# A change to a kernel

A Trainium2 kernel in Tile. Each change is traced through the code before it is run; then its result is given, and at the end why.

## The inputs

From the reference program:

~~~python
D_MODEL = 1024
BATCH = 1
SEQ = 256
DEPTH = 2
ATT_HEADS = 4
ATT_DIM = 64
ATT_QK = ATT_HEADS * 2 * ATT_DIM
ATT_WIDTH = ATT_HEADS * 2 * ATT_DIM
ROT_DIM = ATT_DIM // 4
ROPE_THETA = 500000.0
Q_BLOCK = 128
GDN_HEADS = 4
GDN_DK = 128
GDN_DV = 128
GDN_WIDTH = GDN_HEADS * GDN_DV
GDN_CONV_CH = 2 * GDN_HEADS * GDN_DK + GDN_WIDTH
CONV_K = 4
GDN_CHUNK = 64
IN_COLS = 2 * ATT_QK + ATT_WIDTH + GDN_CONV_CH + GDN_WIDTH + 2 * GDN_HEADS + 2 * D_MODEL
D_FF = 2816
N_EXPERTS = 8
TOP_K = 2
D_EXPERT = 3584
MOE_BLOCK = 256
NORM_EPS = 1e-6
MAX_POS_OFFSET = 4096
kernel_name = 'hybrid_diffattn_gdn_moe_block'
~~~

The reference program's inputs, by name, type and shape:

~~~text
x: float32 [1, 256, 1024]
positions: int32 [1, 256]
norm_mix_w: float32 [2, 1024]
w_in: float32 [2, 1024, 5640]
q_norm_w: float32 [2, 64]
k_norm_w: float32 [2, 64]
lam_vec: float32 [2, 4, 64]
subln_w: float32 [2, 128]
conv_w: float32 [2, 4, 1536]
a_log: float32 [2, 4]
dt_bias: float32 [2, 4]
gdn_norm_w: float32 [2, 128]
w_branch_a: float32 [2, 512, 1024]
w_branch_b: float32 [2, 512, 1024]
w_out: float32 [2, 1024, 1024]
norm_ffn_w: float32 [2, 1024]
ffn_w_gate_up: float32 [1, 1024, 5632]
ffn_w_down: float32 [1, 2816, 1024]
router_w: float32 [1, 1024, 8]
router_b: float32 [1, 8]
moe_w_gate_up: float32 [1, 8, 1024, 7168]
moe_w_down: float32 [1, 8, 3584, 1024]
~~~

## The kernel

This version passes the check below. Parts that the changes do not touch are left out, as marked.

~~~python
import math
from contextlib import ExitStack
import numpy as np
import concourse.bass as bass
import concourse.bacc as bacc
import concourse.tile as tile
from concourse import mybir
from concourse.bass_utils import run_bass_kernel_spmd
F32 = mybir.dt.float32
F32R = mybir.dt.float32r
I32 = mybir.dt.int32
AF = mybir.ActivationFunctionType
ALU = mybir.AluOpType
AX = mybir.AxisListType
P = 128
S = 256
NB = S // P
D = 1024
KD = D // P
# ... lines 20 to 31 left out
D_EXP = 3584
# ... lines 33 to 36 left out
K_TRI, K_IOTA, K_JLT, K_ROPE, K_TOK, K_KEPT = 0, 256, 384, 448, 456, 460
# ... lines 38 to 41 left out
HALF = P // 2
def few(q):
    return RANKS[q] >= 5
def shape_constants():
# ... lines 46 to 54 left out
    c[:, K_TOK:K_TOK + 4] = np.arange(P)[:, None] + np.array([0, P, S, 0])
    c[:, K_POS:K_POS + 8] = RANKS
    c[:, K_POS + 8:K_POS + 16] = [HALF if few(i) else P for i in range(N_EXP)]
# ... lines 58 to 61 left out
    for i, b in enumerate(LEVELS):
# ... lines 63 to 65 left out
class Even:
    def __init__(self, pool, small):
        self.pool, self.small = pool, small
    def tile(self, shape, dtype, past=0, **kw):
        n = math.prod(shape[1:])
        if past:
            return self.pool.tile([shape[0], n + 128], dtype, **kw)[:, past:past + n].rearrange("p (a b) -> p a b", a=shape[1])
        return (self.small if n % 64 else self.pool).tile(shape, dtype, **kw)
def build(ctx, tc, nc, A, out, upto=99):
    whp = hp = None
    PSUM = bass.MemoryType.PSUM
    cp = Even(ctx.enter_context(tc.tile_pool(name="cp", bufs=1)), ctx.enter_context(tc.tile_pool(name="cs", bufs=1)))
    rawp = ctx.enter_context(tc.tile_pool(name="rawp", bufs=NRAW))
    cb = ctx.enter_context(tc.tile_pool(name="cb", bufs=1))
    V, T, G, SC = nc.vector, nc.tensor, nc.gpsimd, nc.scalar
    x = cp.tile([P, NB, D], F32, name="x")
# ... lines 82 to 85 left out
    K = cp.tile([P, K_KEPT], F32, name="K")
    tri = K[:, K_TRI:K_TRI + 256]
    ones = K[:, K_TRI + 128:K_TRI + 256]
# ... lines 89 to 94 left out
    def psb(shape, name):
        return pp.tile(shape, F32, tag="b", bufs=3, name=name)
    def psc(shape, name, which=None):
        if which is None:
# ... lines 99 to 103 left out
    posi = cp.tile([P, NB], I32, name="posi")
    row = cp.tile([P, R_LV], F32, name="row")
    def late_constants():
        nc.sync.dma_start(K, A["consts"][:, 0:K_KEPT])
# ... lines 108 to 123 left out
    def split(raw_ap, shape, name):
        h = whp.tile(shape, F32R, tag="wh", name=f"wh_{name}")
        lo = whp.tile(shape, F32R, tag="wl", name=f"wl_{name}")
        n = shape[1] // pieces[0]
        for i in range(pieces[0]):
            q = slice(i * n, (i + 1) * n)
            SC.copy(h[:, q], raw_ap[:, q])
            V.tensor_tensor(lo[:, q], raw_ap[:, q], h[:, q], op=ALU.subtract)
        return h, lo
    def block(tag, name, shape=(P, UNIT), dtype=F32):
        return cb.tile(list(shape), dtype, tag=tag, name=name)
    ring, nraw, halves = [None] * NRAW, [0], [2]
    def load(src):
# ... lines 137 to 139 left out
        if tag is None:
            raw = rawp.tile([P, UNIT], F32, tag="raw", name=name)
# ... lines 142 to 148 left out
    class Parts:
# ... lines 150 to 154 left out
        def __init__(self, pool, l):
            self.pool, self.turns = pool, {}
            self.blocks = {f"c{i}": block(f"c{i}", f"blk{l}{i}") for i in range(8)}
        def tile(self, shape, dtype, name, tag=None, **kw):
            tag = tag or name
            if tag not in self.PLACES:
                return self.pool.tile(shape, dtype, name=name, tag=tag, **kw)
            i = self.turns.get(tag, 0)
            self.turns[tag] = i + 1
            where, o = self.PLACES[tag][i % len(self.PLACES[tag])]
            v = self.blocks[where][0:shape[0], o:o + math.prod(shape[1:])]
            dims = "abcd"[:len(shape) - 1]
            return v.rearrange(f"p ({' '.join(dims)}) -> p {' '.join(dims)}", **dict(zip(dims, shape[1:])))
    def weight_cols(w, u0, nk, name):
        subs = []
        for u in range(nk // 4):
            raw = load(w[u0 + u]).rearrange("p (k n) -> p k n", k=4)
            for s in range(2):
                h, lo = split(raw[:, 2 * s:2 * s + 2, :], [P, 2, 512], f"{name}_{u}_{s}")
                subs.append((4 * u + 2 * s, h, lo))
        return subs
    def weight_rows(w, u, name):
        raw = load(w[u]).rearrange("p (k n) -> p k n", k=2)
        return [split(raw[:, s, :], [P, D], f"{name}_{s}") for s in range(2)]
    class Stream:
# ... lines 180 to 183 left out
        def load_to(self, n):
            while len(self.raws) < min(n, len(self.units)):
                c, u = self.units[len(self.raws)]
                self.raws.append(load(c["w"][c["u0"] + u]).rearrange("p (k n) -> p k n", k=4))
        def split_to(self, n):
            while len(self.subs) < min(n, 2 * len(self.units)):
# ... lines 190 to 193 left out
                self.subs.append(split(raw, [P, 2, 512], f"{c['name']}_{u}_{i % 2}"))
        def run(self, done, now):
            i = 0
            for c in self.chunks:
                while c["need"] is not None and (c["need"] not in done or now[0] < done[c["need"]]):
# ... lines 199 to 201 left out
                if c["held"]:
# ... lines 203 to 213 left out
                for s in range(0 if c["held"] else nk // 2):
# ... lines 215 to 217 left out
                    for t in range(4):
                        if tok:
# ... lines 220 to 222 left out
                            first, last = k == 0, k == nk - 1
                            mm(o, ah[:, k, bs], wh[:, t // 2, :], first, False)
                            mm(o, ah[:, k, bs], wl[:, t // 2, :], False, False)
                            mm(o, al[:, k, bs], wh[:, t // 2, :], False, last)
                        else:
                            o = ps[t // 2][:, t % 2, :]
                            q = slice(t * P, (t + 1) * P)
                            for kk in range(2):
                                k = 2 * s + kk
                                first, last = k == 0, k == nk - 1
                                mm(o, wh[:, kk, q], ah[:, k, :], first and t % 2 == 0, False)
# ... lines 234 to 238 left out
    def interleave(chains, stream):
# ... lines 240 to 242 left out
        while live or fill is not None:
            for st in live:
                if st[2] is not None and st[2] in done:
                    st[1], st[2] = done[st[2]], None
                if st[2] is None and st[1] <= now[0]:
                    try:
                        r = next(st[0])
                    except StopIteration:
                        live.remove(st)
                        break
                    if isinstance(r, str):
                        st[2] = r
                    else:
                        now[0] += r[0]
                        st[1] = now[0] + r[1]
                    break
            else:
                if fill is not None:
                    try:
                        r = next(fill)
# ... lines 263 to 265 left out
                    now[0] += 0.2 if r is None else r
                else:
                    now[0] += 0.2
    def mm(o, lhsT, rhs, start, stop):
        T.matmul(o, lhsT, rhs, start=start, stop=stop)
    def wstat(subs, act, nt, ps, nk):
        ah, al = act
        for k0, wh, wl in subs:
            for t in range(nt):
                o = ps[t // 2][:, t % 2, :]
                cs_ = slice(t * P, (t + 1) * P)
                for kk in range(2):
                    k = k0 + kk
                    first, last = k == 0, k == nk - 1
                    mm(o, wh[:, kk, cs_], ah[:, k, :], first and t % 2 == 0, False)
# ... lines 281 to 284 left out
        V.tensor_scalar(a, src, scale, eps, op0=ALU.mult, op1=ALU.add)
# ... lines 286 to 293 left out
    def norm_scale(pool, tag, bufs):
# ... lines 295 to 301 left out
        V.scalar_tensor_tensor(a, ss[:, :, 0], D * EPS, ss[:, :, 1], op0=ALU.add, op1=ALU.add)
# ... lines 303 to 305 left out
    def turn_x(kp):
        ps = psb([P, 2, S], "pnt")
# ... lines 308 to 312 left out
    def turned(pool, w, name, past=0):
        if past:
            both = pool.tile([P, 2 * KD, S], F32R, past=past, tag="hh", name=f"hh_{name}")
            hh, hl = both[:, 0:KD, :], both[:, KD:2 * KD, :]
# ... lines 317 to 319 left out
        for kp in range(KD // 2):
# ... lines 321 to 324 left out
            for i in range(2):
                k = 2 * kp + i
                V.scalar_tensor_tensor(hl[:, k, :], ps[:, i, :], w[:, k:k + 1], hh[:, k, :], op0=ALU.mult, op1=ALU.subtract)
        return hh, hl
    def scales(pool):
        r = norm_scale(pool, "cs", 2)
        rc = pool.tile([P, NB], F32, name="rc")
        V.tensor_scalar(rc, r, math.sqrt(D), None, op0=ALU.mult)
# ... lines 333 to 346 left out
    def attention_constants(mp):
# ... lines 348 to 353 left out
        V.tensor_reduce(ls, lp.rearrange("p l a d -> p (l a) d"), axis=AX.X, op=ALU.add)
        SC.activation(ls, ls, AF.Exp)
        lsv = ls.rearrange("p (l a) -> p l a", a=2)
        V.tensor_tensor(nlam, lsv[:, :, 1], lsv[:, :, 0], op=ALU.subtract)
        for l in range(DEPTH):
            lam_init = 0.8 - 0.6 * math.exp(-0.3 * l)
            V.tensor_scalar(nlam[:, l:l + 1], nlam[:, l:l + 1], lam_init, None, op0=ALU.subtract)
        posf = cp.tile([P, NB], F32, name="posf")
        V.tensor_copy(posf, posi)
        inv = K[:, K_ROPE:K_ROPE + 8]
# ... lines 364 to 367 left out
        c1 = 6.28125
        c2 = float(np.float32(np.round((TWO_PI - c1) * 2.0 ** 21) / 2.0 ** 21))
        c3 = float(np.float32(TWO_PI - c1 - c2))
        MAGIC = 12582912.0
        for i, (off, add) in enumerate(((0.25, math.pi / 2), (0.0, 0.0))):
            n = cp.tile([P, NB, 8], F32, name=f"n{i}")
            V.tensor_scalar(n, ang, 1.0 / TWO_PI, off, op0=ALU.mult, op1=ALU.add)
            V.tensor_scalar(n, n, MAGIC, None, op0=ALU.add)
            V.tensor_scalar(n, n, MAGIC, None, op0=ALU.subtract)
# ... lines 377 to 384 left out
    def mixer(l, mp):
# ... lines 386 to 409 left out
        def conv(c, dst):
            def evict(ps):
                for i in range(2):
                    acc = mp.tile([P, 2, S], F32, tag="cv", bufs=2, name="cacc")
                    src = mp.tile([P, 2, S], F32, tag="cs", bufs=2, name="csrc")
                    V.tensor_tensor(src, ps[i], rB, op=ALU.mult)
                    for j in range(2):
                        t = 4 * c + 2 * i + j
                        SC.activation(acc[:, j, :], src[:, j, :], AF.Copy, scale=cw[:, 3, t:t + 1])
                        for sh in range(1, 4):
                            V.scalar_tensor_tensor(acc[:, j, sh:], src[:, j, :S - sh], cw[:, 3 - sh, t:t + 1],
                                                   acc[:, j, sh:], op0=ALU.mult, op1=ALU.add)
                    d = dst[:, 2 * i:2 * i + 2, :]
                    SC.activation(d, acc, AF.Tanh)
                    V.scalar_tensor_tensor(d, d, 1.0, acc, op0=ALU.add, op1=ALU.mult)
            return evict
        def square_sums(src, name):
            sq = mp.tile([P, HEADS, S], F32, tag="t4", bufs=2, name=f"sq{name}")
            SC.activation(sq, src, AF.Square)
            ps = psb([P, NB, HEADS], f"pss{name}")
# ... lines 430 to 433 left out
        def head_norm(b, po, bank, extra, name):
# ... lines 435 to 438 left out
            V.tensor_reduce(ss, sq, axis=AX.X, op=ALU.add)
            if extra is None:
# ... lines 441 to 444 left out
            on = mp.tile([P, HEADS, P], F32, name="on", **tmp)
            V.tensor_tensor(on, po, r[:, :, None].to_broadcast([P, HEADS, P]), op=ALU.mult)
            def turn():
# ... lines 448 to 451 left out
            return turn
        def gdn_pre(done, now):
            w8s = mp.tile([P, KD, 16], F32R, name="w8s")
            SC.copy(w8s[:, :, 0:8], w8)
            V.tensor_tensor(w8s[:, :, 8:16], w8, w8s[:, :, 0:8], op=ALU.subtract)
            pb = psb([16, S], "pb")
# ... lines 458 to 463 left out
            pb2 = psb([P, NB, 16], "pb2")
# ... lines 465 to 481 left out
            V.tensor_scalar(w1, w1, 1.0, None, op0=ALU.subtract)
# ... lines 483 to 493 left out
            pgc = psb([P, NB, HEADS], "pgc")
# ... lines 495 to 499 left out
            for hh in range(2):
                pr = psb([P, 2, S], "pr")
# ... lines 502 to 505 left out
                for i in range(2):
                    h = 2 * hh + i
                    V.scalar_tensor_tensor(E0[:, h, :], pr[:, i, :], gc[:, 0, h:h + 1], M[:, K_MUP:K_MUP + 256],
                                           op0=ALU.subtract, op1=ALU.add)
                    V.scalar_tensor_tensor(E1[:, h, :], pr[:, i, P:S], gc[:, 1, h:h + 1], M[:, K_MUP:K_MUP + 128],
                                           op0=ALU.subtract, op1=ALU.add)
# ... lines 512 to 521 left out
            for h in range(HEADS):
                pk = psb([P, S + P], "pk")
# ... lines 524 to 530 left out
        def solve(b):
            def chain(done, now):
# ... lines 533 to 541 left out
                V.tensor_tensor(Sb, idb, Nb, op=ALU.subtract)
                V.transpose(Tb.rearrange("p h c -> p (h c)"), Sb.rearrange("p h c -> p (h c)"))
                for i in range(1, len(LEVELS)):
                    Nb = level(i)
                    yield 0.85, 2.0
                    pX = psb([P, HEADS, P], "pX")
# ... lines 548 to 552 left out
                    pT = psb([P, HEADS, P], "pT")
                    for h in range(HEADS):
                        mm(pT[:, h, :], Si[:, b, h, :], X[:, h, :], True, True)
                    V.tensor_tensor(Tb, Tb, pT, op=ALU.subtract)
                    V.transpose(Sb.rearrange("p h c -> p (h c)"), Tb.rearrange("p h c -> p (h c)"))
                yield 0.43, 2.0
                pX = psb([P, HEADS, 32], "pX")
                X = mp.tile([P, HEADS, P], F32, tag=f"X{b}", name="X")
                pT = psb([P, HEADS, 32], "pT")
                pairs = [(slice(q, q + 32), slice(q + 32, q + 64)) for q in (0, 64)]
                for a, c in pairs:
# ... lines 564 to 567 left out
                for a, c in pairs:
# ... lines 569 to 574 left out
                pX = psb([P, HEADS, 64], "pX")
# ... lines 576 to 580 left out
                pS = psb([P, HEADS, 64], "pS")
# ... lines 582 to 587 left out
        def gdn_qk(done, now):
# ... lines 589 to 592 left out
            for h in range(HEADS):
                pq = psb([P, S + P], "pq")
# ... lines 595 to 600 left out
        def gdn_post(done, now):
            yield "cv"
            for b in range(NB):
                pv = psb([P, HEADS, P], "pv")
# ... lines 605 to 610 left out
            pU = psb([P, HEADS, P], "pU")
# ... lines 612 to 616 left out
            pR = psb([P, HEADS, P], "pR")
# ... lines 618 to 620 left out
            V.tensor_tensor(R, vm[:, 1, :, :], pR, op=ALU.subtract)
            yield 0.85, 1.3
            yield "A"
            po0 = psb([P, HEADS, P], "po0")
            for h in range(HEADS):
                mm(po0[:, h, :], E0[:, h, 0:P], vn[:, 0, h, :], True, True)
            turn0 = head_norm(0, po0, psb, qe, "b")
            yield 0.85, 0.0
            yield "S1"
            pU2 = psb([P, HEADS, P], "pU2")
# ... lines 631 to 634 left out
            po1 = psb([P, HEADS, P], "po1")
# ... lines 636 to 638 left out
            turn1 = head_norm(1, po1, psb, qe, "b")
# ... lines 640 to 644 left out
            for b, turn in enumerate((turn0, turn1)):
                pt_ = turn()
# ... lines 647 to 650 left out
                V.tensor_tensor(obl[:, :, bs], u, obh[:, :, bs], op=ALU.subtract)
# ... lines 652 to 656 left out
        def qk_evict(m):
            def evict(ps):
                rs = mp.tile([P, NB, 8], F32, tag="rs", bufs=2, name="rs")
                for b in range(NB):
# ... lines 661 to 664 left out
                    V.tensor_reduce(rs[:, b, :], sq, axis=AX.X, op=ALU.add)
# ... lines 666 to 674 left out
        def attention(done, now):
            yield "ak"
            for b in range(NB):
# ... lines 678 to 687 left out
                V.tensor_tensor(x1, rc, rb_, op=ALU.subtract)
# ... lines 689 to 699 left out
            def scores(h):
                pr_ = mp.tile([P, 2, S + P], F32, tag="pr_", bufs=2, name="pr_")
                st = mp.tile([P, 2, 2, NB], F32, tag="st", bufs=3, name="st")
# ... lines 703 to 709 left out
                V.tensor_reduce(st[:, 0, :, 0], pr_[:, :, 0:P], axis=AX.X, op=ALU.max)
                V.tensor_reduce(st[:, 0, :, 1], pr_[:, :, P:P + S], axis=AX.X, op=ALU.max)
                V.tensor_scalar(st[:, 0], st[:, 0], -0.125, None, op0=ALU.mult)
                for m in range(2):
                    for b in range(NB):
                        q = slice(0, P) if b == 0 else slice(P, P + S)
                        SC.activation(pr_[:, m, q], pr_[:, m, q], AF.Exp, bias=st[:, 0, m, b:b + 1], scale=0.125,
                                      accum_out=st[:, 1, m, b:b + 1])
                V.reciprocal(st[:, 1], st[:, 1])
                V.tensor_scalar(st[:, 1, 1, :], st[:, 1, 1, :], nlam[:, l:l + 1], None, op0=ALU.mult)
                for b in range(NB):
                    q = slice(0, P) if b == 0 else slice(P, P + S)
                    SC.activation(pr_[:, 1, q], pr_[:, 1, q], AF.Copy, scale=st[:, 1, 1, b:b + 1])
                    V.scalar_tensor_tensor(pr_[:, 0, q], pr_[:, 0, q], st[:, 1, 0, b:b + 1], pr_[:, 1, q],
                                           op0=ALU.mult, op1=ALU.add)
                return pr_
            def turn(h, pr_):
# ... lines 727 to 733 left out
            for h in range(HEADS):
                yield 1.3, 3.0
                nxt = scores(h + 1) if h + 1 < HEADS else None
                if nxt is not None:
# ... lines 738 to 740 left out
                turn(h, pr)
# ... lines 742 to 745 left out
            turns = []
            for b in range(NB):
# ... lines 748 to 752 left out
                turns.append(head_norm(b, po[b], psc, None, "a"))
# ... lines 754 to 756 left out
            for b in range(NB):
                pt_ = turns[b]()
                bs = slice(b * P, (b + 1) * P)
                SC.activation(oa[:, 0, :, bs], pt_, AF.Copy, scale=subw[:, l:l + 1])
                V.scalar_tensor_tensor(oa[:, 1, :, bs], pt_, subw[:, l:l + 1], oa[:, 0, :, bs], op0=ALU.mult, op1=ALU.subtract)
# ... lines 762 to 771 left out
        sg = {}
        def gate_evict(g, c):
            def evict(ps):
                tag, bufs = ((("t4", 2), ("kT", 1)), (("t4", 2), ("qT", 1)))[g][c]
                t = sg[g, c] = mp.tile([P, HEADS, S], F32, tag=tag, bufs=bufs, name=f"sg{g}{c}")
# ... lines 777 to 782 left out
        def yb_evict(c):
            def evict(ps):
                t = sg[1, c]
# ... lines 786 to 789 left out
        def ya_evict(c):
            def evict(ps):
# ... lines 792 to 794 left out
                ga, gb_, mh, ml = sg[0, c], sg[1, c], mg["h"], mg["l"]
                for i in range(2):
# ... lines 797 to 801 left out
                    V.scalar_tensor_tensor(ml[:, q2, :], ga[:, q, :], 0.5, mh[:, q2, :], op0=ALU.mult, op1=ALU.subtract)
# ... lines 803 to 809 left out
        def chunk(name, w, u0, nk, a, tok, evict, lat, need=None, held=False):
            return dict(name=name, w=w, u0=u0, nk=nk, act=a, tok=tok, evict=evict, lat=lat, need=need, held=held)
        class Late:
            def __init__(self, d, *keys):
                self.d, self.keys = d, keys
            def __iter__(self):
                v = self.d[self.keys[0]] if len(self.keys) == 1 else [self.d[k] for k in self.keys]
                return iter(v)
        wa, wb, wo = A["w_branch_a"][l], A["w_branch_b"][l], A["w_out"][l]
        stream = Stream([
# ... lines 820 to 835 left out
            chunk("wo1", wo, 2, KD, Late(mg, "h", "l"), True, out_evict(1), 0.0, held=True),
# ... lines 837 to 846 left out
    def ffn(l, fp):
# ... lines 848 to 851 left out
        po = [[psb([P, 512], f"pd{b}{n}") if (b, n) != (1, 1) else psc([P, 512], "pd11", 0) for n in range(2)]
# ... lines 853 to 858 left out
        def down(c, ah, al):
            w2 = weight_rows(wd, c, f"fd{c}")
            steps = [(s, n, b) for s in range(2) for n in range(2) for b in range(NB)]
            if 2 * c + 1 == nff - 1:
                steps.sort(key=lambda t: t[1:])
            for s, n, b in steps:
                wh, wl = w2[s]
                first, last = c + s == 0, 2 * c + s == nff - 1
                bs, ns = slice(b * P, (b + 1) * P), slice(512 * n, 512 * (n + 1))
                mm(po[b][n], ah[:, s, bs], wh[:, ns], first, False)
# ... lines 869 to 871 left out
        for c in range(nff // 2):
            pg, pu = [bank(f"pf{i}") for i in range(2)]
            wstat(weight_cols(wg, 2 * c, KD, f"fg{c}"), act, 4, [pg, pu], KD)
            gt = fp.tile([P, 2, S], F32, tag="gt", bufs=2, name="gt")
            up = fp.tile([P, 2, S], F32, tag="up", bufs=2, name="up")
            V.tensor_tensor(gt, pg, rB, op=ALU.mult)
            SC.activation(gt, gt, AF.Silu)
            V.tensor_tensor(up, pu, rB, op=ALU.mult)
            V.tensor_tensor(gt, gt, up, op=ALU.mult)
            ah = fp.tile([P, 2, S], F32R, tag="ah", bufs=3, name="ah")
            al = fp.tile([P, 2, S], F32R, tag="al", bufs=3, name="al")
            SC.copy(ah, gt)
            V.tensor_tensor(al, gt, ah, op=ALU.subtract)
            if pend:
                down(*pend)
            pend = (c, ah, al)
        down(*pend)
        with tc.high_priority():
            for n in range(2):
# ... lines 891 to 897 stand in the diff
            return tc.keep_in_program_order(ins)
        class Weights:
            def __init__(self, srcs, name):
                self.srcs, self.name = srcs, name
                self.raws, self.his, self.los = [], [], []
            def hi(self, n, first=None):
                while len(self.his) < min(n, len(self.srcs)):
                    i = len(self.his)
                    raw = load(source(*self.srcs[i]))
                    if first:
                        h = block(first, f"wh_{self.name}{i}", dtype=F32R)
                        SC.copy(h, raw)
                    else:
                        h = wp.tile([P, UNIT], F32R, tag="wh", bufs=4, name=f"wh_{self.name}{i}")
                        pin(SC.copy(h, raw))
                    self.raws.append(raw)
                    self.his.append(h)
            def lo(self, n):
                while len(self.los) < min(n, len(self.srcs)):
                    i = len(self.los)
                    self.hi(i + 1)
                    raw, h = self.raws[i], self.his[i]
                    if i % 3 == 0:
                        w = block("c7", f"wl_{self.name}{i}", dtype=F32R)
                    else:
                        w = wp.tile([P, UNIT], F32R, tag="wl", bufs=2, name=f"wl_{self.name}{i}")
                    pin(V.tensor_tensor(w, raw, h, op=ALU.subtract))
                    self.los.append(w)
            def take(self, i):
                self.hi(i + 4)
                self.lo(i + 3)
                return self.his[i], self.los[i]
        who = ep.tile([P, E], I32, name="who")
        number = [0] + [None] * (E - 1)
        def source(name, q, u):
            if number[q] is None:
                number[q] = nc.values_load(who[0:1, q:q + 1], engines=[mybir.EngineType.SP], min_val=0, max_val=E - 1)
            return A[name][number[q], u]
        def sources(order):
            srcs, prev = [], []
            for q, c in order:
# ... lines 939 to 947 stand in the diff
            nc.scalar.dma_start(wn, A["norm_moe"].partition_broadcast(P))
            V.tensor_scalar(wn, wn, math.sqrt(D), None, op0=ALU.mult)
            rw = ep.tile([P, KD, E], F32, name="rw")
            nc.scalar.dma_start(rw, A["router_w"].rearrange("p (k n) -> p k n", k=KD))
            wc = cols[:, V_FFN + 8 * l:V_FFN + 8 * l + 8]
            V.scalar_tensor_tensor(rw, rw, math.sqrt(D), wc[:, :, None].to_broadcast([P, KD, E]), op0=ALU.mult, op1=ALU.mult)
            hT = ep.tile([P, KD, S], F32, tag="hTe", bufs=2, name="hTr")
            xs = [ep.tile([P, D], F32, tag=("xs0", "hTf")[b], name=f"xs{b}") for b in range(NB)]
            pl = [psc([P, E], f"pl{b}", b) for b in range(NB)]
            ss = ep.tile([P, NB, 2], F32, name="nss")
            a = ep.tile([P, NB], F32, name="nra")
            r = ep.tile([P, NB], F32, name="nr")
            work = wp.tile([P, UNIT], F32, tag="wl", bufs=2, name="work")
            gt, eq = (work[:, i * NB * E * E:(i + 1) * NB * E * E].rearrange("p (b e j) -> p b e j", b=NB, e=E) for i in range(2))
            rank, lg, ex = (work[:, 2 * NB * E * E + i * NB * E:2 * NB * E * E + (i + 1) * NB * E].rearrange("p (b e) -> p b e", b=NB)
# ... lines 963 to 969 stand in the diff
            slot = ep.tile([P, NB, E], F32, name="slot")
            def scores(b, n):
                ns = slice(512 * n, 512 * (n + 1))
                ps = psb([P, 4, P], "pnt")
                for i in range(4):
                    T.transpose(ps[:, i, :], x[:, b, (4 * n + i) * P:(4 * n + i + 1) * P], ident)
                SC.copy(hT[:, 4 * n:4 * n + 4, b * P:(b + 1) * P], ps)
                sq = ep.tile([P, 512], F32, tag="eah", bufs=1, name="nsq")
                SC.activation(sq, x[:, b, ns], AF.Square, accum_out=ss[:, b, n:n + 1])
                for k in range(4 * n, 4 * n + 4):
                    mm(pl[b], hT[:, k, b * P:(b + 1) * P], rw[:, k, :], k == 0, k == KD - 1)
            def choose(b):
                c = slice(b, b + 1)
                V.scalar_tensor_tensor(a[:, c], ss[:, b, 0:1], D * EPS, ss[:, b, 1:2], op0=ALU.add, op1=ALU.add)
                G.tensor_tensor(r[:, c], a[:, c], mhalf, op=ALU.pow)
                V.scalar_tensor_tensor(lg[:, b, :], pl[b], r[:, c], rb, op0=ALU.mult, op1=ALU.add)
                lj, le = lg[:, b, None, :].to_broadcast([P, E, E]), lg[:, b, :, None].to_broadcast([P, E, E])
# ... lines 987 to 990 left out
                V.tensor_reduce(rank[:, b, :], gt[:, b], axis=AX.X, op=ALU.add)
                V.tensor_scalar(sel[:, b, :], rank[:, b, :], 1.5, None, op0=ALU.is_lt)
                pc = psa([P, E], "pc")
# ... lines 994 to 1006 left out
                weigh(b, 0)
            for b in range(NB):
                scores(b, 1)
                weigh(b, 1)
                choose(b)
        gate = ep.tile([P, NB, E], F32, name="gate")
        slotp = ep.tile([P, NB, E], F32, name="slotp")
        kp = ep.tile([P, 3 * E], F32, name="kp")
        nc.scalar.dma_start(kp, A["consts"][:, K_POS:K_COLS])
        iota2 = ep.tile([P, P], F32, name="iota2")
        halves2 = ep.tile([P, HALF], F32, name="halves2")
        for i in range(2):
            G.tensor_copy(iota2[:, HALF * i:HALF * (i + 1)], iota[:, 0:HALF])
        G.tensor_tensor(halves2, ident[:, 0:HALF], ident[:, HALF:P], op=ALU.add)
        held = ep.tile([P, NB, E, 3], F32, name="held")
        xd = dram.tile([S, D], F32, name="xd")
# ... lines 1023 to 1028 stand in the diff
            pcn = psb([P, E], "pcn")
            for b in range(NB):
                mm(pcn, ones, sel[:, b, :], b == 0, b == NB - 1)
            cnt = ep.tile([P, 2, E], F32, name="cnt")
            V.tensor_copy(cnt[:, 0], pcn)
            V.tensor_copy(cnt[:, 1], cnt[:, 0])
            V.tensor_scalar(cnt[:, 1, 0:1], cnt[:, 0, 0:1], float(S + 1), None, op0=ALU.add)
            cj, ce = cnt[:, 1, None, :].to_broadcast([P, E, E]), cnt[:, 1, :, None].to_broadcast([P, E, E])
            V.tensor_tensor(eq[:, 0], cj, ce, op=ALU.is_equal)
            V.tensor_tensor(gt[:, 0], cj, ce, op=ALU.is_gt)
            V.tensor_tensor(eq[:, 0], eq[:, 0], jlt, op=ALU.mult)
            V.tensor_tensor(gt[:, 0], gt[:, 0], eq[:, 0], op=ALU.add)
            V.tensor_reduce(cnt[:, 1], gt[:, 0], axis=AX.X, op=ALU.add)
            at = ep.tile([P, E, E], F32, name="at")
            ranks, most_, numbers = (kp[:, 8 * i:8 * i + 8] for i in range(3))
            V.tensor_tensor(at, cnt[:, 1, None, :].to_broadcast([P, E, E]), ranks[:, :, None].to_broadcast([P, E, E]), op=ALU.is_equal)
            def placed(out, v):
                V.tensor_tensor(gt[:, 0], at, v[:, None, :].to_broadcast([P, E, E]), op=ALU.mult)
                V.tensor_reduce(out, gt[:, 0], axis=AX.X, op=ALU.add)
# ... lines 1048 to 1050 left out
            V.tensor_tensor(cnt[:, 1], cnt[:, 1], most_, op=ALU.subtract)
            cmax = ep.tile([P, 1], F32, name="cmax")
            V.tensor_reduce(cmax, cnt[:, 1], axis=AX.X, op=ALU.max)
# ... lines 1054 to 1056 left out
            V.tensor_reduce(mx, lg, axis=AX.X, op=ALU.max)
            V.tensor_tensor(ex, lg, mx[:, :, None].to_broadcast([P, NB, E]), op=ALU.subtract)
            SC.activation(ex, ex, AF.Exp)
            V.scalar_tensor_tensor(ex, slot, 0.0, ex, op0=ALU.is_gt, op1=ALU.mult)
            V.tensor_reduce(mx, ex, axis=AX.X, op=ALU.add)
            V.reciprocal(mx, mx)
            V.tensor_tensor(ex, ex, mx[:, :, None].to_broadcast([P, NB, E]), op=ALU.mult)
            for b in range(NB):
                placed(gate[:, b, :], ex[:, b, :])
                placed(slotp[:, b, :], slot[:, b, :])
            V.tensor_copy(held[:, :, :, 0], K[:, K_TOK:K_TOK + 2, None].to_broadcast([P, NB, E]))
            V.memset(held[:, :, :, 1], 1.0)
            V.tensor_copy(held[:, :, :, 2], gate)
        def experts(off):
            sl, xt = slotp, xs
            if off:
                sl = ep.tile([P, NB, E], F32, name="slot2")
                for b in range(NB):
                    V.tensor_tensor(sl[:, b, :], slotp[:, b, :], kp[:, 8:16], op=ALU.subtract)
# ... lines 1076 to 1108 stand in the diff
                    for kq in range(0, KD, 4):
                        pg_ = psb([P, 4, n], "pgat")
                        if xg is not None:
                            for i in range(4):
                                T.transpose(pg_[:, i], xg[0:n, (kq + i) * P:(kq + i + 1) * P], ident[0:n, 0:n])
                        else:
                            for b in range(NB):
                                for i in range(4):
                                    mm(pg_[:, i], xt[b][:, (kq + i) * P:(kq + i + 1) * P], GM[:, b], b + i == 0, b + i == NB + 2)
                        pin(SC.copy(hs[:, kq:kq + 4, 0, :], pg_))
                        pin(V.tensor_tensor(hs[:, kq:kq + 4, 1, :], pg_, hs[:, kq:kq + 4, 0, :], op=ALU.subtract))
                    return hs, GM, rows
                return turn
            def unit(k):
                used[0] += 1
                return [w.rearrange("p (k n) -> p k n", k=k) for w in ws.take(used[0] - 1)]
            def mp(o, lhsT, rhs, start, stop):
                pin(T.matmul(o, lhsT, rhs, start=start, stop=stop))
            def products(o, parts, wh, wl, first, last):
                if len(parts) == 1:
                    mp(o, parts[0], wh, first, False)
                    mp(o, parts[0], wl, False, last)
                else:
                    mp(o, parts[0], wh, first, False)
                    mp(o, parts[0], wl, False, False)
                    mp(o, parts[1], wh, False, last)
            def gu(hTe, half, name):
                ps = psa([P, 512], f"p{name}")
                for u in range(2):
                    wh, wl = unit(4)
                    for kk in range(4):
                        k = 4 * u + kk
                        parts = [hTe[:, k].rearrange("p a s -> p (a s)")] if half else [hTe[:, k, 0, :], hTe[:, k, 1, :]]
                        products(ps, parts, wh[:, kk, :], wl[:, kk, :], k == 0, k == KD - 1)
                return ps
            def down(e, c, act, py):
                for t2 in range(0, 4, 2):
                    f0 = 4 * c + t2
                    order = [(s, n) for s in range(2) for n in range(2)]
                    if e == E - 1 and f0 + 2 == D_EXP // P:
                        order.sort(key=lambda t: t[1])
                    wh, wl = unit(2)
                    for s, n in order:
                        first, last = f0 + s == 0, f0 + s == D_EXP // P - 1
                        ns = slice(512 * n, 512 * (n + 1))
# ... lines 1154 to 1160 stand in the diff
                for r in range(0, P, n):
                    G.indirect_dma_start(out=acc[:, :], out_offset=bass.IndirectOffsetOnAxis(ap=ri[0:n, 1:2], axis=0),
                                         in_=ys[r:r + n, :], in_offset=None, compute_op=ALU.add)
            def turned_one_hot(GMe):
# ... lines 1165 to 1171 stand in the diff
                for n in range(2):
                    ns = slice(512 * n, 512 * (n + 1))
                    yh = ep.tile([P, 512], F32R, tag="eah", bufs=1, name="yh")
                    yl = ep.tile([P, 512], F32R, tag="eal", bufs=1, name="yl")
                    SC.copy(yh, py[n])
                    V.tensor_tensor(yl, py[n], yh, op=ALU.subtract)
                    for b in range(NB):
                        pso = psb([P, 512], "pso")
                        mm(pso, GT[:, b * P:(b + 1) * P], yh, True, False)
                        mm(pso, GT[:, b * P:(b + 1) * P], yl, False, True)
                        V.scalar_tensor_tensor(x[:, b, ns], pso, gate[:, b, e:e + 1], x[:, b, ns],
                                               op0=ALU.mult, op1=ALU.add)
                        if e == E - 1:
                            write(b, n)
            with tc.high_priority():
                have = gather(0)
            ws.hi(2)
            ws.lo(1)
            with tc.high_priority():
                have = {0: have()}
            if not off:
                gates()
            pend, later = [], []
            def finish():
                st, e, c, act = pend.pop()
                down(e, c, act, st["py"])
                if c == nch - 1:
                    if st["rows"]:
# ... lines 1200 to 1208 stand in the diff
            states, turns = {}, {}
            for v, (e, c) in enumerate(order):
# ... lines 1211 to 1220 stand in the diff
                g = ep.tile([P, 512], F32, tag="egt", bufs=1, name="egt")
                pin(SC.activation(g, pg_, AF.Copy if st["half"] else AF.Silu))
                pu_ = gu(st["hTe"], st["half"], f"u{e}")
                if st["half"]:
                    up = ep.tile([P, 512], F32, tag="eup", bufs=1, name="eup")
# ... lines 1226 to 1242 stand in the diff
                    pt_ = psb([P, 2, 4, HALF], "pef")
# ... lines 1244 to 1250 stand in the diff
                    def parts(a2=a2, sg=sg):
                        pin(SC.copy(a2[:, :, 0, :], sg))
                        pin(V.tensor_tensor(a2[:, :, 1, :], sg, a2[:, :, 0, :], op=ALU.subtract))
                    later.append(parts)
                    act = [a2.rearrange("p t a s -> p t (a s)")]
                else:
                    pt_ = psb([P, 4, NS], "pet")
                    for t in range(4):
                        pin(T.transpose(pt_[:, t, :], g[:, t * P:(t + 1) * P], ident))
                    act = [ep.tile([P, 4, NS], F32R, tag=t, bufs=1, name=t) for t in ("eah", "eal")]
                    pin(SC.copy(act[0], pt_))
                    pin(V.tensor_tensor(act[1], pt_, act[0], op=ALU.subtract))
                if c == 0:
                    if st["half"]:
                        st["py"] = [psa([P, 512], "pya"), psb([P, 512], "pyb")]
# ... lines 1266 to 1272 stand in the diff
        most = nc.values_load(cint[0:1, 0:1], min_val=0, max_val=S)
        with tc.If(most > NS):
            experts(NS)
    with ExitStack() as early:
        hp = Even(early.enter_context(tc.tile_pool(name="hp", bufs=1)), None)
        whp = early.enter_context(tc.tile_pool(name="whp", bufs=4))
        whp.tile([P, BESIDE], F32, tag="beside", bufs=1, name="beside")
        def beside(pool, small):
            pool.tile([P, 128 - BESIDE], F32, tag="beside", name="beside")
            return Even(pool, small)
        if upto >= 1:
            with tc.tile_pool(name="mp0", bufs=1) as mp, tc.tile_pool(name="ms0", bufs=1) as ms:
                pieces[0] = 2
                mixer(0, Parts(beside(mp, ms), 0))
        if upto >= 2:
            with tc.tile_pool(name="fp0", bufs=1) as fp, tc.tile_pool(name="fs0", bufs=1) as fs:
                pieces[0] = 1
                ffn(0, Even(fp, fs))
        if upto >= 3:
            with tc.tile_pool(name="mp1", bufs=1) as mp, tc.tile_pool(name="ms1", bufs=1) as ms:
                pieces[0] = 2
                mixer(1, Parts(beside(mp, ms), 1))
    if upto >= 4:
        with tc.tile_pool(name="wp", bufs=1) as wp, tc.tile_pool(name="over", bufs=1) as over, tc.tile_pool(name="ep", bufs=1) as ep, \
                tc.tile_pool(name="es", bufs=1) as es, \
# ... lines 1298 to 1305 stand in the diff
                write(b, n)
def program(arrays, upto=99):
    nc = bacc.Bacc("TRN2", target_bir_lowering=False, num_devices=1)
    A = {k: nc.dram_tensor(k, a.shape, mybir.dt.from_np(a.dtype), kind="ExternalInput").ap() for k, a in arrays.items()}
    out = nc.dram_tensor("out", (1, S, D), F32, kind="ExternalOutput").ap()
    with tile.TileContext(nc, schedule_with_timeline_sim=True) as tc, ExitStack() as ctx:
        build(ctx, tc, nc, A, out, upto)
    return nc
def host_arrays(inputs):
    f = {k: np.asarray(v) for k, v in inputs.items()}
    def col_units(w):
        k, n = w.shape
        t = w.reshape(k // 512, 4, P, n // 512, 512).transpose(3, 0, 2, 1, 4)
        return t.reshape(-1, P, UNIT)
    def row_units(w):
        return w.reshape(-1, 2, P, D).transpose(0, 2, 1, 3).reshape(-1, P, UNIT)
# ... lines 1322 to 1327 left out
    a["w_in"] = stack([col_units(np.concatenate([w[:, :C_BETA], w[:, C_GA:]], axis=1)) for w in w_in])
# ... lines 1329 to 1331 left out
    w = f["ffn_w_gate_up"][0].reshape(D, 2, D_FF // 256, 256).transpose(0, 2, 1, 3).reshape(D, 2 * D_FF)
# ... lines 1333 to 1349 left out
~~~

## The check

Each version is built for the chip and then run in the instruction-level simulator with its race detector on. The run must end, and the outputs must be finite and agree with the reference within bounds. A version can fail by a data race, a semaphore race, a deadlock, NaN or inf, wrong values, a read of memory that it has not written, or a refusal by the build. The simulator fills memory that was never written with NaN and refuses most reads of bytes that still belong to an earlier tile. Tile gives a tile its slot at its first write; tiles of one tag take their slots in the order in which the code first writes them, while other ready work may be reordered; a deadlock over slots is found when the kernel is built.

## Change 1, to the kernel above

~~~diff
--- before.py
+++ after.py
@@ -891,7 +891,7 @@
                 for b in range(NB):
                     xs = x[:, b, 512 * n:512 * (n + 1)]
                     V.tensor_tensor(xs, xs, po[b][n], op=ALU.add)
-    def moe(l, ep, wp, dram):
+    def moe(l, ep, wp, dram, over):
         NS, E = P, N_EXP
         nch = D_EXP // 512
         def pin(ins):
@@ -939,9 +939,33 @@
                 srcs += [("moe_w_gate_up", q, u + i) for u in (2 * c, 14 + 2 * c) for i in range(2)] + prev
                 prev = [("moe_w_down", q, 2 * c + i) for i in range(2)]
             return srcs + prev
+        def both(many, little, start, end):
+            at = {start + round(i * (end - start) / (len(little) - 1)): v for i, v in enumerate(little)}
+            many = iter(many)
+            return [at[v] if v in at else next(many) for v in range(len(at) + E * nch - len(little))]
         one = lambda q: [(q, c) for c in range(nch)]
-        pairs = one(0) + [(q + i, c) for q in range(1, E - 1, 2) for c in range(nch) for i in range(2)] + one(E - 1)
-        W = Weights(sources(pairs), "e")
+        mixed = both(*(sum([one(q) for q in range(E) if few(q) == f], []) for f in (False, True)), 3, E * nch - 3)
+        begin = {q: mixed.index((q, 0)) for q in range(E)}
+        end = {q: mixed.index((q, nch - 1)) for q in range(E)}
+        def plan():
+            todo, taken = {}, set()
+            prev = {}
+            for q in range(E):
+                prev[q] = max([p for p in range(q) if few(p) == few(q)], default=None)
+            for q in sorted(range(1, E), key=lambda q: begin[q]):
+                first = 1 if prev[q] is None else end[prev[q]] if few(q) else begin[prev[q]] + 1
+                for turn in range(begin[q] - 1, first - 1, -1):
+                    get = max(turn - 2, 1)
+                    if turn > get and not taken & set(range(get, turn)):
+                        break
+                else:
+                    raise AssertionError(q)
+                taken |= set(range(get, turn))
+                todo.setdefault(turn, []).insert(0, ("turn", q))
+                todo.setdefault(get, []).append(("get", q))
+            return todo
+        todo = plan()
+        W = Weights(sources(mixed), "e")
         W.hi(1, "c6")
         with tc.high_priority():
             wn = ep.tile([P, D], F32, tag="hTe", bufs=2, name="wn")
@@ -963,7 +987,7 @@
                             for i in range(3))
             sel = ep.tile([P, NB, E], F32, name="sel")
             slot0 = ep.tile([P, NB, 1], F32, name="slot0")
-            iota0 = ep.tile([P, P], F32, tag="GT", name="iota0")
+            iota0 = ep.tile([P, P], F32, tag="eup", name="iota0")
             iota = K[:, K_IOTA:K_IOTA + P]
             G.tensor_copy(iota0, iota)
             jlt = K[:, K_JLT:K_JLT + 64].rearrange("p (e j) -> p e j", e=E)
@@ -1023,6 +1047,7 @@
         acc = dram.tile([S + P, D], F32, name="acc")
         for b in range(NB):
             nc.scalar.dma_start(xd[b * P:(b + 1) * P, :], xs[b])
+            nc.scalar.dma_start(acc[b * P:(b + 1) * P, :], x[:, b, :])
         nc.scalar.dma_start(acc[S:S + P, :], x[:, 0, :])
         cint = ep.tile([P, 1], I32, name="cint")
         def gates():
@@ -1076,33 +1101,35 @@
                 xt = [ep.tile([P, D], F32, tag=("xs0", "hTf")[b], name=f"xt{b}") for b in range(NB)]
                 for b in range(NB):
                     nc.sync.dma_start(xt[b], xd[b * P:(b + 1) * P, :])
-            order = [v for q in range(E) for v in one(q)] if off else pairs
+            order = [v for q in range(E) for v in one(q)] if off else mixed
             ws = Weights(sources(order), "o") if off else W
             used = [0]
+            def places(e, GM):
+                ph = psb([P, 3], "pheld")
+                for b in range(NB):
+                    mm(ph, GM[:, b], held[:, b, e, :], b == 0, b == NB - 1)
+                rows = ep.tile([P, 3], F32, tag="rows", bufs=4, name="rows")
+                V.tensor_copy(rows, ph)
+                ri = ep.tile([P, 2], I32, tag="ri", bufs=4, name="ri")
+                V.tensor_copy(ri[:, 0:1], rows[:, 0:1])
+                empty = K[:, K_TOK + 2:K_TOK + 3]
+                V.tensor_tensor(rows[:, 1:2], rows[:, 1:2], empty, op=ALU.mult)
+                V.tensor_tensor(rows[:, 0:1], rows[:, 0:1], rows[:, 1:2], op=ALU.subtract)
+                V.tensor_tensor(ri[:, 1:2], rows[:, 0:1], empty, op=ALU.add)
+                return ri, rows
             def gather(e):
-                GM = ep.tile([P, NB, NS], F32, tag="GM", bufs=2, name="GM")
+                GM = ep.tile([P, NB, NS], F32, tag="GM", bufs=1, name="GM")
                 early, half = not off and e == 0, not off and few(e)
                 for b in range(NB):
                     place = slot0[:, b, :] if early else sl[:, b, e:e + 1]
                     V.tensor_tensor(GM[:, b], iota0 if early else iota2 if half else iota, place.to_broadcast([P, NS]), op=ALU.is_equal)
                 xg = rows = None
                 if not off and e:
-                    ph = psb([P, 3], "pheld")
-                    for b in range(NB):
-                        mm(ph, GM[:, b], held[:, b, e, :], b == 0, b == NB - 1)
-                    rows = ep.tile([P, 3], F32, tag="rows", bufs=4, name="rows")
-                    V.tensor_copy(rows, ph)
-                    ri = ep.tile([P, 2], I32, tag="ri", bufs=4, name="ri")
-                    V.tensor_copy(ri[:, 0:1], rows[:, 0:1])
-                    empty = K[:, K_TOK + 2:K_TOK + 3]
-                    V.tensor_tensor(rows[:, 1:2], rows[:, 1:2], empty, op=ALU.mult)
-                    V.tensor_tensor(rows[:, 0:1], rows[:, 0:1], rows[:, 1:2], op=ALU.subtract)
-                    V.tensor_tensor(ri[:, 1:2], rows[:, 0:1], empty, op=ALU.add)
+                    rows = places(e, GM)
                     xg = ep.tile([P, D], F32, tag="xs0", name="xg")
                     n = HALF if half else P
                     G.indirect_dma_start(out=xg[0:n, :], out_offset=None, in_=xd[:, :],
-                                         in_offset=bass.IndirectOffsetOnAxis(ap=ri[0:n, 0:1], axis=0))
-                    rows = (ri, rows)
+                                         in_offset=bass.IndirectOffsetOnAxis(ap=rows[0][0:n, 0:1], axis=0))
                 def turn():
                     n = HALF if half else P
                     hs = ep.tile([P, KD, 2, n], F32R, tag="hTf" if half else "hTe", bufs=1 if half else 2, name="hTe")
@@ -1154,7 +1181,7 @@
                         products(py[n], [a[:, t2 + s, :] for a in act], wh[:, s, ns], wl[:, s, ns], first, last)
             def add_rows(rows, half, py):
                 ri, w = rows
-                ys = ep.tile([P, D], F32, tag="xs0", name="ys")
+                ys = ep.tile([P, D], F32, name="ys")
                 for n in range(2):
                     pin(SC.activation(ys[:, 512 * n:512 * (n + 1)], py[n], AF.Copy, scale=w[:, 2:3]))
                 n = HALF if half else P
@@ -1165,7 +1192,7 @@
                 pgt = psb([P, S], "pgt")
                 for b in range(NB):
                     pin(T.transpose(pgt[:, b * P:(b + 1) * P], GMe[:, b, :], ident))
-                GT = ep.tile([P, S], F32R, tag="GT", bufs=1, name="GT")
+                GT = over.tile([P, S], F32R, tag="GT", bufs=1, name="GT")
                 pin(V.tensor_copy(GT, pgt))
                 return GT
             def scatter(e, GT, py):
@@ -1200,9 +1227,6 @@
                         add_rows(st["rows"], st["half"], st["py"])
                     else:
                         scatter(e, st["GT"], st["py"])
-                    if not off and e == 0:
-                        for b in range(NB):
-                            nc.scalar.dma_start(acc[b * P:(b + 1) * P, :], x[:, b, :])
                     if not off and e == E - 2:
                         for b in range(NB):
                             nc.gpsimd.dma_start(x[:, b, :], acc[b * P:(b + 1) * P, :])
@@ -1211,10 +1235,12 @@
                 if c == 0:
                     hTe, GMe, rows = have.pop(e)
                     half = not off and few(e)
-                    if off or e in (0, E - 1):
+                    if off or e == E - 1:
                         rows = None
                     states[e] = dict(hTe=hTe, GM=GMe, rows=rows, half=half)
                 st = states[e]
+                if not off and v == 1:
+                    st["rows"] = places(e, st["GM"])
                 pg_ = gu(st["hTe"], st["half"], f"g{e}")
                 while later:
                     later.pop()()
@@ -1226,17 +1252,11 @@
                     pin(SC.copy(up, pu_))
                 else:
                     pin(V.tensor_tensor(g, pu_, g, op=ALU.mult))
-                todo = {} if not off else {1: ("get", e + 1), 4: ("turn", e + 1)}
-                if not off:
-                    if e == 0:
-                        todo = {1: ("get", 1), 3: ("turn", 1), 4: ("get", 2), 6: ("turn", 2)}
-                    elif st["half"]:
-                        todo = {1: ("get", e + 1), 3: ("turn", e + 1), 4: ("get", e + 2), 6: ("turn", e + 2)}
-                what, q = todo.get(c, (None, E))
-                if q < E and what == "get":
-                    turns[q] = gather(q)
-                elif q < E:
-                    have[q] = turns.pop(q)()
+                for what, q in ([("get", e + 1)] if c == 1 else [("turn", e + 1)] if c == 4 else []) if off else todo.get(v, []):
+                    if what == "turn" and q < E:
+                        have[q] = turns.pop(q)()
+                    elif q < E:
+                        turns[q] = gather(q)
                 if pend:
                     finish()
                 if st["half"]:
@@ -1244,7 +1264,7 @@
                     for i, r in enumerate((g, up)):
                         for t in range(4):
                             pin(T.matmul(pt_[:, i, t, :], r[:, t * P:(t + 1) * P], halves2, start=i + t == 0, stop=i + t == 4))
-                    sg = ep.tile([P, 4, HALF], F32, tag="GT", bufs=1, name="esg")
+                    sg = ep.tile([P, 4, HALF], F32, tag="eup", bufs=1, name="esg")
                     pin(SC.activation(sg, pt_[:, 0], AF.Silu))
                     pin(V.tensor_tensor(sg, pt_[:, 1], sg, op=ALU.mult))
                     a2 = ep.tile([P, 4, 2, HALF], F32R, tag="ea2", bufs=1, name="ea2")
@@ -1266,7 +1286,7 @@
                     else:
                         st["py"] = [psc([P, 512], f"py{n}", n) for n in range(2)]
                 pend.append((st, e, c, act))
-                if c == nch - 3 and not st["rows"]:
+                if c == (0 if off else nch - 2) and (off or e == E - 1):
                     st["GT"] = turned_one_hot(st["GM"])
             finish()
         experts(0)
@@ -1298,8 +1318,8 @@
                 tc.tile_pool(name="dram", bufs=1, space=bass.MemoryType.DRAM) as dram:
             ring[:] = ["c3", "c1", "c2", "c0", "c4", "c5", "c6"] + [None] * NRAW
             nraw[0] = 0
-            over.tile([P, 384], F32, name="over")
-            moe(1, Even(ep, es), wp, dram)
+            over.tile([P, 128], F32, name="over")
+            moe(1, Even(ep, es), wp, dram, over)
     if upto < 4:
         for n in range(2):
             for b in range(NB):
~~~

### Trace

1. The diff, in order.
 - `moe` gains `over`.
 - `pairs` becomes `mixed`, with `begin`, `end` and `plan()`.
 - `iota0` moves from tag `GT` to `eup`.
 - `acc[0:256] <- x` moves before `gates()`.
 - `places` is factored out, and tag `GM` drops from 2 buffers to 1.
 - `ys` leaves tag `xs0` for its own.
 - `GT` moves to pool `over`.
 - The `acc` copy after expert 0 goes.
 - Expert 0 gets rows at `v == 1`.
 - `todo` is now indexed by `v`.
 - `esg` moves to `eup`.
 - The `turned_one_hot` condition changes.
 - The `over` filler shrinks from 384 to 128 floats.

2. Which experts are half? `RANKS` is left out. The old schedule had `e == 0` fetch 1 and 2, and each half expert fetch `e + 1` and `e + 2`, which fits half = 2, 4, 6 and full = 0, 1, 3, 5, 7. Then `little` has 21 entries and `many` 35. Keys are `3 + round(2.5 i)`: 3, 5, 8, 11, 13, 15, 18, 21, 23, ..., 51, 53. They are 21 distinct places, and the range is 21 + 56 - 21 = 56.

3. The order by hand gives these spans.
 - Full: 0 at 0..9, 1 at 10..20, 3 at 22..32, 5 at 34..44, 7 at 46..55.
 - Half: 2 at 3..18, 4 at 21..35, 6 at 38..53.

 Half steps are never adjacent.

4. `plan()` by hand, in order of `begin` (2, 1, 4, 3, 5, 6, 7).
 - 2: get 1, turn 2.
 - 1: get 7, turn 9.
 - 4: `first` 18, get 18, turn 20.
 - 3: turns 21, 20 and 19 collide with 18 and 19, so get 16, turn 18.
 - 5: get 31, turn 33. 6: get 35, turn 37. 7: get 43, turn 45.

 No assertion fires, and every turn precedes `have.pop`. At 18 `insert(0, ...)` puts turn 3 before get 4.

5. Does one `xs0` slot suffice? On the main path the sequence is xs0, xg2, xg1, xg3, xg4, xg5, xg6, xg7. Each turn comes before the next get, the tie at 18 included. `ys` no longer sits between them, so no tile of the tag is written while an earlier one still has readers later in the code.

6. Does `hTf` with one buffer hold? Turn 4 at 20 follows expert 2's last `gu` at 18, and turn 6 at 37 follows 35. For `hTe` with two buffers, turn 1 at 9 takes the one `hT` left. Turn 3 at 18 takes expert 0's, whose last read is at 9. Turn 5 at 33 follows 20, and turn 7 at 45 follows 32. No wait points forward.

7. Does `GM` with one buffer lose a one-hot? GM0 is read by the early turn and by `places(e, st["GM"])` at `v == 1`. That call stands before the `todo` loop of the same trip, where `gather(2)` writes the next GM. Later GMs are read inside `gather` alone, since `xg` is set. GM7, from 43, is read at `c == 5` (v = 54) with no gather after it. In the `off` pass GM is read in the turn and at `c == 0`, and the next get is at `c == 1`. That reuse is ordered by the release.

8. Are the inputs of `places` for expert 0 written? `held` and `gate` are filled in `gates()`, which runs before the loop. `GM0` comes from `slot0` and `iota0`, the operands already used to gather expert 0, and `held[:, b, 0, :]` is the rank-0 column. The text forces expert 0 to rank 0 by adding `S + 1`. A filled place gives its token; an empty one gives `S + p`, unique per partition. The Trainium skill's DMA page requires unique indices within one scatter, and these are.

9. Do four `rows` slots suffice? The order is 0 and 2 (v = 1), 1 (7), 3 (16), 4 (18). Rows 0 are last read by `add_rows` when (0,6) is finished at v = 10, ahead of 18. `ri` follows the same pattern. Closed.

10. `acc` and `x`: is the early copy complete? Nothing printed writes `x` between that copy and expert 7's scatter except the reload from `acc`. Expert 0 formerly changed `x` through `scatter`; now `st["rows"]` sends it to `acc`. The reload runs when expert 6 finishes at v = 54. Expert 5 finished at 45, 4 at 36 and 3 at 33, so all seven sums are issued before it. The DMA page warns that an accumulate holds nothing between its read and its write. Each one names the whole `acc[:, :]` tile, so Tile's dependency tracking makes each wait for the one before.

11. `eup` with one buffer: `iota0` (read by gather 0), then `up` at v = 3, then `sg` in the same trip. `sg` is first written by `SC.activation(sg, pt_[:, 0])`, after the eight matmuls that read `g` and `up`. `sg` is read by `parts` at v + 1, before any later `up`. Could the pinned order stall? PE reads `up` first, then ACT writes `sg`, and nothing earlier in the order needs `sg`. No cycle.

12. `GT` in `over`: 256 floats plus 128 filler equals the old 384. In `off`, the trip `(e, 0)` first runs `finish()`, which scatters `e - 1` from the old GT, then writes the new one. On the main path it is written once.

13. PSUM: full experts' `psc` pair is freed by `finish` at v = 10 before expert 1 takes it at the end of that trip. `pya` and `pyb` of expert 2 are freed at 19, before expert 4 asks at 21. Only one half expert is alive at a time. `pheld` at `v == 1` comes before any `pyb`. The definition of `psa` is left out, but its users per trip are unchanged.

14. Weights: `unit` takes four, then the previous trip's two, which is how `sources(mixed)` lists them. The first units of expert 2 are at index 16, fetched after `gates()` is issued, so `who` has its writer earlier in the code.

15. Space in `ep`: `ys` +4096 B, `GM` -1024 B, `GT` -1024 B, so +2048 B per partition; `over` 0. Some other tiles and sizes are left out, so the total cannot be formed. This remains open.

16. Weighing. The schedule, slots and accumulate order all close. The riskiest new access is expert 0's path through `places` into `acc`, closed by `st["rows"] = places(e, st["GM"])` standing before the `todo` loop and by the early `acc` copy. The residual risk is a build refusal over the 2 KiB. The forecast is a pass.

Verdict before the run: it passes the check (chance of passing: 77 in 100).

### Result

The version passed the check. It also gave the right result on a Trainium2 chip.

## Why change 1 passed

A near version deadlocked:

~~~text
DeadlockException: Deadlock detected!
Tile GM_14314 (needed by I-14315, InstTensorTensor from kernel.py::1125) is waiting for a slot of tag 'GM' (without tag= or offset=, a tile's tag is its name) of pool 'ep' (bufs=1); all of that tag's slots are held by GM_14107.
Tile raw361_14579 (needed by I-14580, InstDMACopy from kernel.py::146) is waiting for a slot of tag 'c3' of pool 'cb' (bufs=1); all of that tag's slots are held by raw349_14335.
Tile raw362_14607 (needed by I-14608, InstDMACopy from kernel.py::146) is waiting for a slot of tag 'c1' of pool 'cb' (bufs=1); all of that tag's slots are held by raw350_14363.
[cut]
~~~

From that version to this one:

~~~diff
--- before.py
+++ after.py
@@ -1287,5 +1287,5 @@
                         st["py"] = [psc([P, 512], f"py{n}", n) for n in range(2)]
                 pend.append((st, e, c, act))
-                if c == nch - 2 and (off or e == E - 1):
+                if c == (0 if off else nch - 2) and (off or e == E - 1):
                     st["GT"] = turned_one_hot(st["GM"])
             finish()
~~~

The place where this version could most easily break is tag `GM`, cut to `bufs=1`. A gather can write its one-hot only once the code's last reader of the previous one has been issued.

In the `off` pass, `gather(e + 1)` runs in trip `c == 1`. `turned_one_hot(st["GM"])` also reads the old tile. Under `c == (0 if off else nch - 2)` that read stands at the end of trip 0, before the gather, so the slot comes free.

The near version read it at `c == nch - 2`, which is trip 5 in both passes. The next GM then had to precede a reader of the GM it displaces. The message reports the resulting wait: `GM_14314`, needed by an `InstTensorTensor`, waits while `GM_14107` holds the only slot. The message does not name the pass. It is likely expert 0 of the `off` pass, because the main pass has no gather after expert 7's get at v = 43, and its read comes at v = 54. The waits on `c3` and `c1` are likely weight loads stuck behind it.

The rule, from the message and the check's text, is that a tag's tiles take slots in code order, and a held slot is not free until the last reader of its tile has run.

The trace in hindsight. The forecast was right, and step 7 decided it: "at `c == 0`, and the next get is at `c == 1`" is exactly what the near version lacked. Step 12 closes the matching reuse of `GT`. The spans, `plan()`, rows and index 16 recount as written. Step 2 infers the half experts from removed code because `RANKS` is left out; step 13 rests on the left-out `psa`. Step 15's open doubt, +2048 B in `ep`, is settled by the build.

To carry over. When a change cuts a tag to one buffer, find the last reader of each tile in every pass that shares the code, and check that it stands before the next first write of that tag.
